# A change to a kernel

A Trainium2 kernel in Tile for eight cores. Each change is traced through the code before it is run; then its result is given, and at the end why.

## The inputs

From the reference program:

~~~python
D_MODEL = 1024
BATCH = 1
SEQ = 2048
DEPTH = 1
D_MIX = D_MODEL
ATTN_HEAD_DIM = 64
ATTN_HEADS = (D_MIX // 2) // ATTN_HEAD_DIM
ATTN_WIDTH = ATTN_HEADS * ATTN_HEAD_DIM
DILATED_PATTERNS = ((128, 1), (512, 4), (2048, 16))
ALIBI_MAX_BIAS = 8.0
HGRN_KEY_DIM = 128
HGRN_VAL_DIM = 128
HGRN_HEADS = (D_MIX - ATTN_WIDTH) // HGRN_VAL_DIM
HGRN_WIDTH = HGRN_HEADS * HGRN_VAL_DIM
HGRN_FDIM = HGRN_HEADS * HGRN_KEY_DIM
HGRN_CHUNK = 64
IN_SPLITS = (ATTN_WIDTH, ATTN_WIDTH, ATTN_WIDTH, HGRN_FDIM, HGRN_FDIM, HGRN_FDIM, HGRN_WIDTH, HGRN_WIDTH)
D_IN = 3 * ATTN_WIDTH + 3 * HGRN_FDIM + 2 * HGRN_WIDTH
N_EXPERTS = 16
CAPACITY_FACTOR = 2
D_FF_EXPERT = D_MODEL
NORM_EPS = 1e-6
NEG_INF = -1e30
kernel_name = "hybrid_dilated_attn_hgrn2_ecmoe"
_drawn_inputs = setup_float32
def setup_float32(seed: int = 0) -> dict:
    key = jax.random.key(0)
    ks = jax.random.split(key, 16)
    f32 = jnp.float32
    nrm = lambda k, shape, fan_in: jax.random.normal(k, shape, f32) * (fan_in ** -0.5)
    gain = lambda k, shape: 1.0 + 0.02 * jax.random.normal(k, shape, f32)
    return {
        "x": jax.random.normal(ks[0], (BATCH, SEQ, D_MODEL), f32),
        "norm1_w": gain(ks[1], (DEPTH, D_MODEL)),
        "w_in": nrm(ks[2], (DEPTH, D_MODEL, D_IN), D_MODEL),
        "attn_q_norm_w": gain(ks[3], (DEPTH, ATTN_HEAD_DIM)),
        "attn_k_norm_w": gain(ks[4], (DEPTH, ATTN_HEAD_DIM)),
        "hgrn_lb_fwd": 1.0 + 0.1 * jax.random.normal(ks[5], (DEPTH + 1, HGRN_FDIM), f32),
        "hgrn_lb_bwd": 1.0 + 0.1 * jax.random.normal(ks[6], (DEPTH + 1, HGRN_FDIM), f32),
        "hgrn_out_norm_w": gain(ks[7], (DEPTH, HGRN_VAL_DIM)),
        "w_out": nrm(ks[8], (DEPTH, D_MIX, D_MODEL), D_MIX),
        "norm2_w": gain(ks[9], (DEPTH, D_MODEL)),
        "w_router": nrm(ks[10], (DEPTH, D_MODEL, N_EXPERTS), D_MODEL),
        "w_expert_gate": nrm(ks[11], (DEPTH, N_EXPERTS, D_MODEL, D_FF_EXPERT), D_MODEL),
        "w_expert_up": nrm(ks[12], (DEPTH, N_EXPERTS, D_MODEL, D_FF_EXPERT), D_MODEL),
        "w_expert_down": nrm(ks[13], (DEPTH, N_EXPERTS, D_FF_EXPERT, D_MODEL), D_FF_EXPERT),
    }
def setup_float32(seed=0):
    import zlib
    import numpy as np
    out = dict(_drawn_inputs(seed))
    spreads = {}
    factors = {'norm1_w': 3.321,
     'attn_q_norm_w': 8.0,
     'attn_k_norm_w': 8.0,
     'hgrn_lb_fwd': 8.0,
     'hgrn_lb_bwd': 8.0,
     'hgrn_out_norm_w': 4.904,
     'norm2_w': 3.984}
    for name, (base, spread) in spreads.items():
        noise = np.random.default_rng([zlib.crc32(name.encode()), seed]).standard_normal(out[name].shape)
        drawn = base * np.exp(spread * noise) if base else spread * noise
        out[name] = jnp.asarray(drawn.astype(out[name].dtype))
    for name, factor in factors.items():
        out[name] = (out[name] * factor).astype(out[name].dtype)
    return out
def setup_inputs():
    return {k: jnp.asarray(v).astype(jnp.bfloat16) for k, v in setup_float32(0).items()}
~~~

## The kernel

This version passes the check below. Parts that the changes do not touch are left out, as marked.

~~~python
import concourse.bass as bass
import concourse.tile as tile
from concourse import mybir
from concourse.kernels.custom_comms import mesh
F32 = mybir.dt.float32
BF = mybir.dt.bfloat16
HF = mybir.dt.float16
I32 = mybir.dt.int32
U32 = mybir.dt.uint32
AF = mybir.ActivationFunctionType
OP = mybir.AluOpType
AX = mybir.AxisListType
ALL = [list(range(8))]
EPS = 1e-6
S = 2048
NB = 16
KC = 8
def _dbg(tc, name, ap):
    return None
def input_shard_spec():
    ax = ("core_a", "core_b", "hbm")
    return {
        "w_expert_gate": (None, ax, None, None),
        "w_expert_up": (None, ax, None, None),
        "w_expert_down": (None, ax, None, None),
    }
def kernel(tc, ins, outs):
# ... lines 28 to 32 left out
    es = contextlib.ExitStack()
    with es:
# ... lines 35 to 43 left out
        def pA(name="pa"):
            return psA.tile([128, 512], F32, name=name, tag="a")
        def pS(name="pss"):
            return psS.tile([128, 512], F32, name=name, tag="s")
        def pC(name="pcc"):
            return psC.tile([128, 512], F32, name=name, tag="c")
        onesb = const.tile([128, 128], BF, name="onesb")
        nc.gpsimd.memset(onesb[:], 1.0)
        onesh = const.tile([128, 128], HF, name="onesh")
        nc.gpsimd.memset(onesh[:], 1.0)
        identb = const.tile([128, 128], BF, name="identb")
        nc.gpsimd.affine_select(out=identb[:], in_=onesb[:], pattern=[[-1, 128]], compare_op=OP.is_equal,
                                fill=0.0, base=0, channel_multiplier=1)
        ijh = const.tile([128, 2, 128], HF, name="ijh")
# ... lines 58 to 62 left out
        permh = const.tile([128, 128], HF, name="permh")
        nc.vector.tensor_copy(permh[:], ijh[:, bass.ds(par, 1), :].rearrange("p a b -> p (a b)"))
        mhalf = const.tile([128, 1], F32, name="mhalf")
        nc.gpsimd.memset(mhalf[:], -0.5)
        epst = const.tile([128, 1], F32, name="epst")
        nc.gpsimd.memset(epst[:], EPS)
        slt = const.tile([128, 8], F32, name="slt")
        for i in range(8):
            nc.gpsimd.memset(slt[:, i:i + 1], 2.0 ** (-(i + 1)))
        slope = const.tile([128, 1], F32, name="slope")
# ... lines 73 to 76 left out
        def load_x(j):
            t = xpool.tile([128, 1024], BF, name="xt", tag="xt")
            blk = par * (15 - 2 * j) + j
            nc.sync.dma_start(out=t[:], in_=x[0, bass.ds(blk * 128, 128), :])
            return t
        n1 = const.tile([128, KC], BF, name="n1")
        w_in = ins["w_in"]
        wraw = {}
        def load_w(name, off, n, eng):
            t = wts.tile([128, KC, n], BF, name="wr_" + name)
            src = w_in[0].rearrange("(k p) c -> p k c", p=128)
            eng.dma_start(out=t[:], in_=src[:, :, bass.ds(off, n)])
            wraw[name] = t
        xts = [load_x(0), load_x(1)]
        with nc.allow_non_contiguous_dma(reason="small"):
# ... lines 92 to 98 left out
        lbt = const.tile([128, 2], BF, name="lbt")
        lbr = const.tile([128, 2, 2], BF, name="lbr")
        wqk = const.tile([128, 2], BF, name="wqk")
        won = const.tile([128, 1], BF, name="won")
        with nc.allow_non_contiguous_dma(reason="small"):
# ... lines 104 to 109 left out
        wqkf = const.tile([128, 1], F32, name="wqkf")
        nc.vector.tensor_scalar(wqkf[0:64], wqk[0:64, 0:1], 0.125, None, OP.mult)
        nc.vector.tensor_copy(wqkf[64:128], wqk[64:128, 0:1])
        n1f = const.tile([128, KC], F32, name="n1f")
        nc.vector.tensor_copy(n1f[:], n1[:])
        wqkh = wts.tile([128, KC, 128], HF, name="wqkh")
        wvh = wts.tile([128, KC, 128], HF, name="wvh")
# ... lines 117 to 128 left out
        oml = const.tile([128, 1], F32, name="oml")
        lbd = const.tile([128, 1], F32, name="lbd")
# ... lines 131 to 133 left out
        omlh = const.tile([128, 2], F32, name="omlh")
        nc.vector.tensor_scalar(omlh[:, 0:1], oml[:], -0.5, None, OP.mult)
        nc.vector.tensor_scalar(omlh[:, 1:2], oml[:], 0.5, None, OP.mult)
        fb = const.tile([128, 1], F32, name="fb")
        nc.vector.tensor_scalar(fb[:], oml[:], -0.5, 1.0, OP.mult, OP.add)
        bpool = mp
        dist = bpool.tile([128, 256], F32, name="dist")
        nc.gpsimd.iota(dist[:], pattern=[[1, 256]], base=-64, channel_multiplier=-1, allow_small_or_imprecise_dtypes=True)
        dneg = bpool.tile([128, 256], F32, name="dneg")
# ... lines 143 to 149 left out
        for d in (1, 4, 16):
            b = bpool.tile([128, 256], BF, name=f"bias{d}")
            nc.vector.tensor_scalar(b[:], dneg[:], slope[:], float(d), OP.mult, OP.mult)
            bias[d] = b
        mask = bpool.tile([128, 576], HF, name="mask")
# ... lines 155 to 157 left out
        for l in range(7):
            B = 1 << l
# ... lines 160 to 167 left out
        wout = woutp.tile([128, 8, 1024], BF, name="wout")
        wgt = wts.tile([128, KC, 512], BF, name="wgt")
        wrt = woutp.tile([128, KC, 16], BF, name="wrt")
        n2b = woutp.tile([128, 1024], BF, name="n2b")
        xo = woutp.tile([128, 2, 1024], BF, name="xo")
        wex = {}
        def late_loads():
            nc.sync.dma_start(out=xo[:], in_=x[0, bass.ds(pid * 256, 256), :].rearrange("(t p) d -> p t d", p=128))
            nc.sync.dma_start(out=wgt[:], in_=w_in[0].rearrange("(k p) c -> p k c", p=128)[:, :, 3584:4096])
            nc.sync.dma_start(out=wout[:], in_=ins["w_out"][0].rearrange("(k p) c -> p k c", p=128))
            nc.sync.dma_start(out=wrt[:], in_=ins["w_router"][0].rearrange("(k p) c -> p k c", p=128))
            nc.sync.dma_start(out=n2b[:], in_=ins["norm2_w"][0:1, :].to_broadcast([128, 1024]))
        def load_expert(pool, e, nm):
            t = pool.tile([128, KC, 1024], BF, name=f"we_{nm}{e}")
            nc.sync.dma_start(out=t[:], in_=ins["w_expert_" + nm][0, e].rearrange("(k p) c -> p k c", p=128))
            wex[nm, e] = t
        act = mp
        hT = wts.tile([128, KC, S], HF, name="hT")
        ss = const.tile([128, NB], F32, name="ss")
        rr = const.tile([128, NB], F32, name="rr")
        hpool = pr_.enter_context(tc.sbuf_pool(name="hpool", bufs=3, side="right"))
        sqj = longp.tile([128, 1024], BF, name="sqj")
        def normalise(xt_, sscol, rcol, dst):
            nc.scalar.activation(sqj[:], xt_[:], AF.Square, accum_out=sscol)
            nc.vector.tensor_scalar(rcol, sscol, 1.0 / 1024, EPS, OP.mult, OP.add)
            nc.gpsimd.tensor_tensor(rcol, rcol, mhalf[:], OP.pow)
            nc.vector.tensor_scalar(dst, xt_[:], rcol, None, OP.mult)
        def transpose_block(h, dst, perm, eng):
            pt = psA.tile([128, KC, 128], HF, name="ptr", tag="a")
            for kc in range(KC):
                nc.tensor.transpose(pt[:, kc, :], h[:, kc * 128:(kc + 1) * 128], perm)
            if eng == 0:
                nc.scalar.activation(dst, pt[:], AF.Copy)
            else:
                nc.vector.tensor_copy(dst, pt[:])
        for j in range(NB):
# ... lines 204 to 206 left out
            h = hpool.tile([128, 1024], HF, name="h", tag="h")
            normalise(xt_, ss[:, j:j + 1], rr[:, j:j + 1], h[:])
            transpose_block(h, hT[:, :, j * 128:(j + 1) * 128], permh[:], 1 if j % 4 != 3 else 0)
        late_loads()
        kT = act.tile([128, S], HF, name="kT")
        qT = act.tile([128, S], HF, name="qT")
        vT = act.tile([128, S], HF, name="vT")
# ... lines 214 to 218 left out
        bones = const.tile([128, 128], BF, name="bones")
# ... lines 220 to 223 left out
        qh = hg.tile([128, S], HF, name="qh")
        qp = hg.tile([128, S], HF, name="qp")
        kh = hg.tile([128, S], HF, name="kh")
        fl = [hg.tile([128, S >> l], F32, name=f"f{l}") for l in range(8)]
        vh = hg.tile([128, NB, 128], HF, name="vh")
        tmp = pr_.enter_context(tc.sbuf_pool(name="tmp", bufs=2, side="right"))
        def proj(w, c):
            p = pA("pproj")
            for kc in range(KC):
                nc.tensor.matmul(p[:], w[:, kc, :], hT[:, kc, c * 512:(c + 1) * 512], start=(kc == 0), stop=(kc == KC - 1))
            return p
        for c in range(4):
            cs = slice(c * 512, (c + 1) * 512)
            p = proj(wfh, c)
            th = tmp.tile([128, 512], F32, name="th", tag="th")
            nc.scalar.activation(th[:], p[:], AF.Tanh, scale=0.5)
            nc.vector.tensor_scalar(kh[:, cs], th[:], omlh[:, 0:1], omlh[:, 1:2], OP.mult, OP.add)
            nc.vector.tensor_scalar(fl[0][:, cs], th[:], omlh[:, 1:2], fb[:], OP.mult, OP.add)
            p = proj(whq, c)
            nc.scalar.activation(qh[:, cs], p[:], AF.Silu)
            nc.vector.tensor_tensor(qp[:, cs], qh[:, cs], fl[0][:, cs], OP.mult)
            pv = pA("pv")
            for jj in range(4):
                j = 4 * c + jj
                for kc in range(KC):
                    nc.tensor.matmul(pv[:, jj * 128:(jj + 1) * 128], hT[:, kc, j * 128:(j + 1) * 128], whi[:, kc, :],
                                     start=(kc == 0), stop=(kc == KC - 1))
            nc.scalar.activation(vh[:, 4 * c:4 * c + 4, :].rearrange("p a b -> p (a b)"), pv[:], AF.Copy)
            for l in range(7):
                w = 512 >> l
                src = fl[l][:, c * w:(c + 1) * w].rearrange("p (b two) -> p b two", two=2)
                nc.vector.tensor_tensor(fl[l + 1][:, c * (w // 2):(c + 1) * (w // 2)], src[:, :, 0], src[:, :, 1], OP.mult)
            p = proj(wqkh, c)
            sq = tmp.tile([128, 512], BF, name="sq", tag="sq")
            nc.scalar.activation(sq[:], p[:], AF.Square)
            pm = pS("pms")
            nc.tensor.matmul(pm[:], bones[:], sq[:], start=True, stop=True)
            rq = tmp.tile([128, 512], F32, name="rq", tag="rq")
            nc.scalar.activation(rq[:], pm[:], AF.Ln, bias=epst[:])
            nc.scalar.activation(rq[:], rq[:], AF.Exp, scale=-0.5)
            nc.vector.scalar_tensor_tensor(qT[0:64, cs], p[0:64, :], wqkf[0:64], rq[0:64, :], OP.mult, OP.mult)
            nc.vector.scalar_tensor_tensor(kT[0:64, cs], p[64:128, :], wqkf[64:128], rq[64:128, :], OP.mult, OP.mult)
            p = proj(wvh, c)
            nc.scalar.activation(vT[0:64, cs], p[0:64, :], AF.Copy)
        _dbg(tc, "qT", qT[:])
        _dbg(tc, "kT", kT[:])
# ... lines 270 to 272 left out
        hTo = wts.tile([128, KC, 256], HF, name="hTo")
        sso = longp.tile([128, 2], F32, name="sso")
        rro = longp.tile([128, 2], F32, name="rro")
        for t in range(2):
            h = hpool.tile([128, 1024], HF, name="h", tag="h")
# ... lines 278 to 280 left out
        for kc in range(KC):
            nc.vector.tensor_scalar(wgh[:, kc, :], wgt[:, kc, :], n1f[:, kc:kc + 1], None, OP.mult)
        sg = longp.tile([128, 4, 256], HF, name="sg")
        for g2 in range(2):
            p = pA("pg")
            for u in range(2):
                hh = g2 * 2 + u
                for kc in range(KC):
                    nc.tensor.matmul(p[:, u * 256:(u + 1) * 256], wgh[:, kc, hh * 128:(hh + 1) * 128], hTo[:, kc, :],
                                     start=(kc == 0), stop=(kc == KC - 1))
            nc.scalar.activation(sg[:, 2 * g2:2 * g2 + 2, :].rearrange("p a b -> p (a b)"), p[:], AF.Silu)
        pr_.close()
        wpool = es.enter_context(tc.sbuf_pool(name="wpool", bufs=1, side="right", reuse_waits="tile"))
        for e_, nm_ in ((0, "gate"), (0, "up"), (0, "down"), (1, "gate")):
            load_expert(wpool, e_, nm_)
        vd = {}
        vpool = mp
        for d in (1, 4, 16):
            vd[d] = vpool.tile([128, NB, 66], HF, name=f"v{d}")
            vv = vT[:].rearrange("p (l r) -> p r l", r=d)
            npr = NB // d
            for g in range(2):
                pt = psA.tile([128, 8, 128], HF, name="pvt", tag="a")
                for i in range(8):
# ... lines 305 to 308 left out
        sbA = longp.tile([128, 8, 256], BF, name="sbA")
        stf = hg.tile([128, 128], F32, name="stf")
        nc.vector.memset(stf[:], 0.0)
        spool = mid.enter_context(tc.sbuf_pool(name="spool", bufs=3))
        atp = mid.enter_context(tc.sbuf_pool(name="atp", bufs=5))
        sth = spool.tile([128, 128], BF, name="sth", tag="sth")
        nc.vector.memset(sth[:], 0.0)
        for c4 in range(4):
            pas = []
            for cc in range(4):
                c = c4 * 4 + cc
                ts_ = slice(c * 128, (c + 1) * 128)
                pa = pA("pAa")
                nc.tensor.matmul(pa[:, 0:128], kh[:, ts_], qh[:, ts_], start=True, stop=True, skip_group_check=True)
                pas.append(pa)
            p6 = pS("p6")
            for l in range(7):
                B = 1 << l
                for cc in range(4):
                    c = c4 * 4 + cc
                    ts_ = slice(c * 128, (c + 1) * 128)
                    qv = qp[:, ts_].rearrange("p (b two t) -> p b two t", two=2, t=B)[:, :, 1, :]
                    if l < 6:
                        o = pas[cc][:, 128 + 64 * l:192 + 64 * l].rearrange("p (b t) -> p b t", t=B)
                        nc.tensor.matmul(o, kh[:, ts_], qv, start=False, stop=True, skip_group_check=True)
                    else:
                        o = p6[:, 64 * cc:64 * cc + 64].rearrange("p (b t) -> p b t", t=B)
                        nc.tensor.matmul(o, kh[:, ts_], qv, start=(cc == 0), stop=True, skip_group_check=True)
                qs = slice(c4 * 512, (c4 + 1) * 512)
                qv = qp[:, qs].rearrange("p (b two t) -> p b two t", two=2, t=B)[:, :, 1, :]
                kv = kh[:, qs].rearrange("p (b two t) -> p b two t", two=2, t=B)[:, :, 0, :]
                nblk = 512 // (2 * B)
                w = 512 >> l
                fv = fl[l][:, c4 * w:(c4 + 1) * w].rearrange("p (b two) -> p b two", two=2)
                nc.vector.tensor_tensor(qv, qv, fv[:, :, 0:1].to_broadcast([128, nblk, B]), OP.mult)
                nc.gpsimd.tensor_tensor(kv, kv, fv[:, :, 1:2].to_broadcast([128, nblk, B]), OP.mult)
            at6 = atp.tile([128, 4, 64], HF, name="at6", tag="at6")
            nc.vector.tensor_tensor(at6[:], p6[:, 0:256].rearrange("p (c t) -> p c t", t=64),
                                    mask[:, 512:576].rearrange("p (o t) -> p o t", o=1).to_broadcast([128, 4, 64]), OP.mult)
            pkt = psA.tile([128, 4, 128], HF, name="pkt", tag="a")
# ... lines 349 to 351 left out
            ktk = atp.tile([128, 4, 128], HF, name="ktk", tag="ktk", bufs=2)
            nc.scalar.activation(ktk[:], pkt[:], AF.Copy)
            for cc in range(4):
                c = c4 * 4 + cc
                ts_ = slice(c * 128, (c + 1) * 128)
                at = atp.tile([128, 512], HF, name="at", tag="at")
                nc.vector.tensor_tensor(at[:], pas[cc][:], mask[:, 0:512], OP.mult)
                po = pC("po")
                nc.tensor.matmul(po[:, 0:128], vh[:, c, :], at[:, 0:128], start=True, stop=False, skip_group_check=True)
                for l in range(6):
                    B = 1 << l
                    o = po[:, 0:128].rearrange("p (b two t) -> p b two t", two=2, t=B)[:, :, 1, :]
                    nc.tensor.matmul(o, vh[:, c, :], at[:, 128 + 64 * l:192 + 64 * l].rearrange("p (b t) -> p b t", t=B),
                                     start=False, stop=False, skip_group_check=True)
                nc.tensor.matmul(po[:, 64:128], vh[:, c, :], at6[:, cc, :], start=False, stop=False, skip_group_check=True)
                nc.tensor.matmul(po[:, 0:128], sth[:], qp[:, ts_], start=False, stop=True, skip_group_check=True)
                pos = par * (7 - 2 * (c // 2)) + c // 2
                hh = (c % 2) * 128
                nc.scalar.activation(sbA[:, bass.ds(pos, 1), hh:hh + 128].rearrange("p a b -> p (a b)"), po[:, 0:128], AF.Copy)
                if c < NB - 1:
                    pu = pS("pu")
                    nc.tensor.matmul(pu[:, 0:128], ktk[:, cc, :], vh[:, c, :], start=True, stop=True)
                    nc.vector.scalar_tensor_tensor(stf[:], stf[:], fl[7][:, c:c + 1], pu[:, 0:128], OP.mult, OP.add)
                    sth = spool.tile([128, 128], BF, name="sth", tag="sth")
                    nc.gpsimd.tensor_copy(sth[:], stf[:])
        _dbg(tc, "sbA", sbA[:])
        ghA = longp.tile([128, 8, 256], BF, name="ghA")
        mesh.tile_mesh_alltoall_device(tc, ghA[:], sbA[:], replica_groups=ALL)
        def sub(t, d, r, a, b):
            return t[:].rearrange("p (l r) -> p r l", r=d)[:, r, a:b]
        tiles = {}
        for d in (1, 4, 16):
            L = S // d
# ... lines 385 to 393 left out
        for d in (16, 4, 1):
            mx[d] = mpool.tile([128, NB], BF, name=f"mx{d}")
# ... lines 396 to 426 left out
        it = mpool.tile([128, 128], F32, name="it")
        nc.vector.memset(it[:], 1.0)
        e1 = mpool.tile([128, 16], BF, name="e1")
        bs1 = mpool.tile([128, 256], BF, name="bs1")
# ... lines 431 to 435 left out
        bs4 = mpool.tile([128, 256], BF, name="bs4")
# ... lines 437 to 441 left out
        e1f = mpool.tile([128, 16], F32, name="e1f")
        nc.vector.tensor_reduce(e1f[:], identb[:].rearrange("p (b r) -> p r b", r=16), AX.X, OP.add)
        nc.vector.tensor_copy(e1[:], e1f[:])
        e4 = mpool.tile([128, 4], BF, name="e4")
        e4f = mpool.tile([128, 4], F32, name="e4f")
        nc.vector.tensor_reduce(e4f[:], identb[:].rearrange("p (b r) -> p r b", r=4), AX.X, OP.add)
        nc.vector.tensor_copy(e4[:], e4f[:])
        r1 = mpool.tile([128, 16, 16], BF, name="r1")
        nc.vector.tensor_tensor(r1[:], mx[1][:].rearrange("p (j o) -> p j o", o=1).to_broadcast([128, 16, 16]),
                                e1[:].rearrange("p (o r) -> p o r", o=1).to_broadcast([128, 16, 16]), OP.mult)
        r4 = mpool.tile([128, 4, 4, 4], BF, name="r4")
# ... lines 453 to 463 left out
        mj = mpool.tile([128, 16], F32, name="mj")
        nc.vector.tensor_tensor(mj[:], pj[:, 0:16], mx[16][:], OP.max)
        mz = mpool.tile([128, 16, 128], BF, name="mz")
# ... lines 467 to 475 left out
        num = act.tile([128, S], F32, name="num")
        ptp = mid.enter_context(tc.sbuf_pool(name="ptp", bufs=4))
        first = True
        for d in (16, 4, 1):
# ... lines 480 to 482 left out
            started = {}
            def flush(ci, d=d):
                nonlocal first
                p = acc.pop(ci)
# ... lines 487 to 501 left out
            while i < NB:
# ... lines 503 to 522 left out
                pt = ptp.tile([128, 512], HF, name="pt", tag="pt")
                nc.scalar.activation(pt[:, 0:off], ps[:, 0:off], AF.Exp)
                for gi, ti in enumerate(grp):
                    r, nn, lo, hi, c0 = tl[ti]
                    L = S // d
                    a = lo
                    while a < hi:
# ... lines 530 to 538 left out
                        nc.tensor.matmul(acc[ci][0:65, cc0:cc0 + b - a], vd[d][:, ti, 0:65],
                                         pt[:, offs[gi] + a - lo:offs[gi] + b - lo], start=st, stop=True, skip_group_check=True)
                        a = b
                    for ci in sorted(acc):
                        end = (ci + 1) * 512
                        if d == 1:
                            last = min(NB - 1, 4 * ci + 4)
                        else:
                            last = 4 * ci + 3
                        if ti >= last:
                            flush(ci)
        rden = mpool.tile([128, S], BF, name="rden")
        nc.scalar.activation(num[64:65, :], num[64:65, :], AF.Ln)
        nc.gpsimd.memset(rden[:], 0.0)
        nc.scalar.activation(rden[64:65, :], num[64:65, :], AF.Exp, scale=-1.0)
        sbB = longp.tile([64, 8, 256], BF, name="sbB")
        for c in range(4):
            pr = pA("pden")
            nc.tensor.matmul(pr[:], onesb[:], rden[:, c * 512:(c + 1) * 512], start=True, stop=True)
            for u in range(2):
                j = 2 * c + u
                pos = par * (7 - 2 * j) + j
                nc.vector.tensor_tensor(sbB[:, bass.ds(pos, 1), :].rearrange("p a b -> p (a b)"),
                                        num[0:64, j * 256:(j + 1) * 256], pr[0:64, u * 256:(u + 1) * 256], OP.mult)
        _dbg(tc, "sbB", sbB[:])
        ghB = longp.tile([64, 8, 256], BF, name="ghB")
        mesh.tile_mesh_alltoall_device(tc, ghB[:], sbB[:], replica_groups=ALL)
        mid.close()
        tl_ = es.enter_context(tc.sbuf_pool(name="tl", bufs=1, reuse_waits="tile"))
        tmp = es.enter_context(tc.sbuf_pool(name="tmp2", bufs=2, reuse_waits="tile"))
        load_expert(tl_, 1, "up")
        load_expert(tl_, 1, "down")
        mxs = es.enter_context(contextlib.ExitStack())
        mxp = mxs.enter_context(tc.sbuf_pool(name="mxp", bufs=1, reuse_waits="tile"))
        mixT = mxp.tile([128, 8, 256], HF, name="mixT")
        gA = ghA[:].rearrange("p (h two) t -> p h two t", two=2)
        oS = mxp.tile([128, 4, 256], F32, name="oS")
        nc.vector.tensor_tensor(oS[:], gA[:, :, 0, :], gA[:, :, 1, ::-1], OP.add)
        sqo = mxp.tile([128, 4, 256], BF, name="sqo")
        nc.scalar.activation(sqo[:], oS[:], AF.Square)
        ones128 = tl_.tile([128, 128], BF, name="ones128")
        nc.gpsimd.memset(ones128[:], 1.0 / 128)
        wonf = tl_.tile([128, 1], F32, name="wonf")
        nc.vector.tensor_copy(wonf[:], won[:])
        ro = mxp.tile([128, 4, 256], F32, name="ro")
        for u in range(2):
            p = pA("pmo")
            nc.tensor.matmul(p[:], ones128[:], sqo[:, 2 * u:2 * u + 2, :].rearrange("p a b -> p (a b)"), start=True, stop=True)
            rv = ro[:, 2 * u:2 * u + 2, :].rearrange("p a b -> p (a b)")
            nc.scalar.activation(rv, p[:], AF.Ln, bias=epst[:])
            nc.scalar.activation(rv, rv, AF.Exp, scale=-0.5)
        nc.vector.scalar_tensor_tensor(oS[:], oS[:], wonf[:], ro[:], OP.mult, OP.mult)
        nc.vector.tensor_tensor(mixT[:, 4:8, :], oS[:], sg[:], OP.mult)
        gB = ghB[:].rearrange("p (h two) t -> p h two t", two=2)
        nc.vector.tensor_copy(mixT[0:64, 0:4, :], gB[:, :, 0, :])
        nc.vector.tensor_copy(mixT[64:128, 0:4, :], gB[:, :, 1, ::-1])
        _dbg(tc, "mixT", mixT[:])
        x1 = tl_.tile([128, 2, 1024], F32, name="x1")
        h2 = tl_.tile([128, 2, 1024], HF, name="h2")
        for t in range(2):
            for dh in range(2):
                p = pA("pop")
                for mc in range(8):
                    nc.tensor.matmul(p[:], mixT[:, mc, t * 128:(t + 1) * 128], wout[:, mc, dh * 512:(dh + 1) * 512],
                                     start=(mc == 0), stop=(mc == 7))
                nc.vector.tensor_tensor(x1[:, t, dh * 512:(dh + 1) * 512], p[:], xo[:, t, dh * 512:(dh + 1) * 512], OP.add)
            ssx = tl_.tile([128, 1], F32, name=f"ssx{t}")
            nc.scalar.activation(sqj[:], x1[:, t, :], AF.Square, accum_out=ssx[:])
            nc.vector.tensor_scalar(ssx[:], ssx[:], 1.0 / 1024, EPS, OP.mult, OP.add)
            nc.gpsimd.tensor_tensor(ssx[:], ssx[:], mhalf[:], OP.pow)
            nc.vector.scalar_tensor_tensor(h2[:, t, :], x1[:, t, :], ssx[:], n2b[:], OP.mult, OP.mult)
        _dbg(tc, "x1", x1[:])
        hall = nc.dram_tensor("hall", [S, 1024], HF)
        h2T = mxp.tile([128, KC, 256], HF, name="h2T")
        for t in range(2):
            transpose_block(h2[:, t, :], h2T[:, :, t * 128:(t + 1) * 128], identh, 1)
        pl = pA("pl")
        for t in range(2):
            for kc in range(KC):
# ... lines 618 to 620 left out
        lmx = tl_.tile([128, 2], F32, name="lmx")
        nc.vector.tensor_reduce(lmx[:], lg, AX.X, OP.max)
        aff = tl_.tile([128, 2, 16], F32, name="aff")
        nc.vector.tensor_tensor(aff[:], lg, lmx[:].rearrange("p (t o) -> p t o", o=1).to_broadcast([128, 2, 16]), OP.subtract)
        nc.scalar.activation(aff[:], aff[:], AF.Exp)
        lsm = tl_.tile([128, 2], F32, name="lsm")
        nc.vector.tensor_reduce(lsm[:], aff[:], AX.X, OP.add)
        nc.vector.reciprocal(lsm[:], lsm[:])
        nc.vector.tensor_tensor(aff[:], aff[:], lsm[:].rearrange("p (t o) -> p t o", o=1).to_broadcast([128, 2, 16]), OP.mult)
        affA = tl_.tile([128, 8, 32], F32, name="affA")
        mesh.tile_mesh_allgather_device(tc, affA[:], aff[:].rearrange("p t e -> p (t e)"), "R p f -> S p R f", replica_groups=ALL)
        mesh.tile_mesh_allgather_device(tc, hall[:, :], h2[:], "R p t d -> S (R t p) d", replica_groups=ALL)
        _dbg(tc, "aff", aff[:])
        mxs.close()
        av = tl_.tile([128, 2, 16], F32, name="av")
        nc.vector.tensor_copy(av[:].rearrange("p e j -> p j e"),
                              affA[:].rearrange("p r (t e) -> p (r t) e", e=16)[:, :, bass.ds(pid * 2, 2)])
        lo = tl_.tile([128, 2], F32, name="lo")
        nc.vector.memset(lo[:], 0.0)
        iok = tl_.tile([128, 16], F32, name="iok")
        nc.gpsimd.iota(iok[:], pattern=[[1, 16]], base=0, channel_multiplier=0, allow_small_or_imprecise_dtypes=True)
        thr = tl_.tile([128, 2, 16], F32, name="thr")
        cmp = tl_.tile([128, 2, 16, 16], BF, name="cmp")
        cntp = tl_.tile([128, 2, 16], BF, name="cntp")
        ge = tl_.tile([128, 2, 16], F32, name="ge")
        nge = tl_.tile([128, 2], F32, name="nge")
        NP = 6
        for ps_ in range(NP):
            step = 16.0 ** (-(ps_ + 1))
            for e in range(2):
                nc.vector.tensor_scalar(thr[:, e, :], iok[:], step, lo[:, e:e + 1], OP.mult, OP.add)
                nc.vector.tensor_tensor(cmp[:, e], av[:, e:e + 1, :].to_broadcast([128, 16, 16]),
                                        thr[:, e, :].rearrange("p (k o) -> p k o", o=1).to_broadcast([128, 16, 16]), OP.is_ge)
            with nc.allow_low_precision(reason="small integers"):
                nc.vector.tensor_reduce(cntp[:], cmp[:], AX.X, OP.add)
            pc = pA("pcnt")
            nc.tensor.matmul(pc[:, 0:32], onesb[:], cntp[:].rearrange("p e k -> p (e k)"), start=True, stop=True)
            nc.vector.tensor_scalar(ge[:], pc[:, 0:32].rearrange("p (e k) -> p e k", e=2), 255.5, None, OP.is_ge)
            nc.vector.tensor_reduce(nge[:], ge[:], AX.X, OP.add)
            nc.vector.tensor_scalar(nge[:], nge[:], -1.0, step, OP.add, OP.mult)
            nc.vector.tensor_tensor(lo[:], lo[:], nge[:], OP.add)
        hi = tl_.tile([128, 2], F32, name="hi")
        nc.vector.tensor_scalar(hi[:], lo[:], 16.0 ** (-NP), None, OP.add)
        sel = tl_.tile([128, 2, 2, 16], BF, name="sel")
        low = tl_.tile([128, 2, 16], BF, name="low")
        for e in range(2):
            nc.vector.tensor_scalar(sel[:, 0, e, :], av[:, e, :], hi[:, e:e + 1], None, OP.is_ge)
            nc.vector.tensor_scalar(low[:, e, :], av[:, e, :], lo[:, e:e + 1], None, OP.is_ge)
        nc.vector.tensor_tensor(sel[:, 1], low[:], sel[:, 0], OP.subtract)
        ut = tl_.tile([128, 128], BF, name="ut")
        nc.gpsimd.affine_select(out=ut[:], in_=onesb[:], pattern=[[1, 128]], compare_op=OP.is_gt, fill=0.0, base=0,
                                channel_multiplier=-1)
        zer = tl_.tile([128, 16], F32, name="zer")
        nc.vector.memset(zer[:], 0.0)
        def prefix(src, nm):
            pp = pA("ppre")
            nc.tensor.matmul(pp[:, 0:32], ut[:], src, start=True, stop=True)
            nc.tensor.matmul(pp[:, 32:64], onesb[:], src, start=True, stop=True)
            tot = tl_.tile([128, 2, 16], F32, name="tot" + nm)
            nc.vector.tensor_copy(tot[:].rearrange("p e j -> p (e j)"), pp[:, 32:64])
            inc = tl_.tile([128, 2, 16], F32, name="inc" + nm)
            for e in range(2):
                nc.vector.tensor_tensor_scan(inc[:, e, :], tot[:, e, :], zer[:], 0.0, OP.add, OP.add)
            pos = tl_.tile([128, 2, 16], F32, name="pos" + nm)
            nc.vector.tensor_tensor(pos[:], inc[:], tot[:], OP.subtract)
            nc.vector.tensor_tensor(pos[:], pos[:], pp[:, 0:32].rearrange("p (e j) -> p e j", e=2), OP.add)
            return pos, inc
        posb, _ = prefix(sel[:, 1].rearrange("p e j -> p (e j)"), "b")
        _, inca = prefix(sel[:, 0].rearrange("p e j -> p (e j)"), "a")
        room = tl_.tile([128, 2], F32, name="room")
        nc.vector.tensor_scalar(room[:], inca[:, :, 15], -1.0, 256.0, OP.mult, OP.add)
        keep = tl_.tile([128, 2, 16], BF, name="keep")
        for e in range(2):
            nc.vector.tensor_scalar(keep[:, e, :], posb[:, e, :], room[:, e:e + 1], None, OP.is_lt)
        nc.vector.tensor_tensor(keep[:], keep[:], sel[:, 1], OP.mult)
        nc.vector.tensor_tensor(keep[:], keep[:], sel[:, 0], OP.add)
        pos, _ = prefix(keep[:].rearrange("p e j -> p (e j)"), "k")
        nkeep = tl_.tile([128, 2, 16], F32, name="nkeep")
        nc.vector.tensor_scalar(nkeep[:], keep[:], -1000.0, 1000.0, OP.mult, OP.add)
        nc.vector.tensor_tensor(pos[:], pos[:], nkeep[:], OP.add)
        _dbg(tc, "pos", pos[:])
        pay = tl_.tile([128, 2, 16, 4], BF, name="pay")
        nc.gpsimd.iota(pay[:, :, :, 0], pattern=[[0, 2], [1, 16]], base=0, channel_multiplier=0, allow_small_or_imprecise_dtypes=True)
        nc.gpsimd.iota(pay[:, :, :, 1], pattern=[[0, 2], [0, 16]], base=0, channel_multiplier=1, allow_small_or_imprecise_dtypes=True)
        nc.vector.tensor_copy(pay[:, :, :, 2], av[:])
        nc.vector.tensor_tensor(pay[:, :, :, 3], av[:], pay[:, :, :, 2], OP.subtract)
        io256 = tl_.tile([128, 256], HF, name="io256")
        nc.gpsimd.iota(io256[:], pattern=[[1, 256]], base=0, channel_multiplier=0, allow_small_or_imprecise_dtypes=True)
        ohp = es.enter_context(tc.sbuf_pool(name="ohp", bufs=4, reuse_waits="tile"))
        idx = tl_.tile([128, 2, 2], U32, name="idx")
        gate = tl_.tile([128, 2, 2], F32, name="gate")
        pay_s = tl_.tile([128, 2, 2, 4], F32, name="pay_s")
        for e in range(2):
            pi0 = pA("pi0")
            pi1 = pA("pi1")
            for j in range(16):
                oh = ohp.tile([128, 256], BF, name="oh", tag="oh")
                nc.vector.tensor_scalar(oh[:], io256[:], pos[:, e, j:j + 1], None, OP.is_equal)
                nc.tensor.matmul(pi0[:, 0:4], oh[:, 0:128], pay[:, e, j, :], start=(j == 0), stop=(j == 15))
                nc.tensor.matmul(pi1[:, 0:4], oh[:, 128:256], pay[:, e, j, :], start=(j == 0), stop=(j == 15))
            for hf, pi in ((0, pi0), (1, pi1)):
                nc.vector.tensor_copy(pay_s[:, e, hf, :], pi[:, 0:4])
                nc.vector.scalar_tensor_tensor(idx[:, e, hf:hf + 1], pay_s[:, e, hf, 0:1], 128.0, pay_s[:, e, hf, 1:2], OP.mult, OP.add)
                nc.vector.tensor_tensor(gate[:, e, hf:hf + 1], pay_s[:, e, hf, 2:3], pay_s[:, e, hf, 3:4], OP.add)
        _dbg(tc, "idx", idx[:])
        _dbg(tc, "gate", gate[:])
        part = [nc.dram_tensor(f"part{i}", [S, 512], BF) for i in range(2)]
        zt = tl_.tile([128, 2048], BF, name="zt")
        nc.gpsimd.memset(zt[:], 0.0)
        for i in range(2):
            for u in range(4):
                nc.scalar.dma_start(out=part[i][u * 512:(u + 1) * 512, :].rearrange("(p a) d -> p (a d)", p=128), in_=zt[:])
        gp = es.enter_context(tc.sbuf_pool(name="gp", bufs=2, reuse_waits="tile"))
        xg = {}
        for e in range(2):
            for hf in range(2):
                t = gp.tile([128, 1024], HF, name=f"xg{e}{hf}", tag=f"xg{e}{hf}", bufs=1)
                nc.gpsimd.indirect_dma_start(t[:], None, hall[:, :], bass.IndirectOffsetOnAxis(ap=idx[:, e, hf:hf + 1], axis=0))
                xg[e, hf] = t
        hid = {}
        for e in range(2):
            xTe = gp.tile([128, KC, 256], HF, name="xTe", tag="xTe")
            for hf in range(2):
                transpose_block(xg[e, hf], xTe[:, :, hf * 128:(hf + 1) * 128], identh, hf)
            hd = gp.tile([128, KC, 256], BF, name="hd", tag="hd")
            hid[e] = hd
            for f in range(8):
                p = pA("pgu")
                for u, nm in enumerate(("gate", "up")):
                    for kc in range(KC):
                        nc.tensor.matmul(p[:, u * 256:(u + 1) * 256], wex[nm, e][:, kc, f * 128:(f + 1) * 128], xTe[:, kc, :],
                                         start=(kc == 0), stop=(kc == KC - 1))
                sl = tmp.tile([128, 256], BF, name="sl", tag="sl")
                nc.scalar.activation(sl[:], p[:, 0:256], AF.Silu)
                nc.vector.tensor_tensor(hd[:, f, :], sl[:], p[:, 256:512], OP.mult)
        rsd = [nc.dram_tensor(f"rsd{i}", [256, 512], BF) for i in range(2)]
        fin = nc.dram_tensor("fin", [2, S, 512], BF)
        for dh in range(2):
            for e in range(2):
                for hf in range(2):
                    p = pA("py")
                    for f in range(8):
                        nc.tensor.matmul(p[:], hid[e][:, f, hf * 128:(hf + 1) * 128], wex["down", e][:, f, dh * 512:(dh + 1) * 512],
                                         start=(f == 0), stop=(f == 7))
                    y = gp.tile([128, 512], BF, name="y", tag="y", bufs=4)
                    nc.scalar.activation(y[:], p[:], AF.Copy, scale=gate[:, e, hf:hf + 1])
                    kw = dict(compute_op=OP.add) if e == 1 else {}
                    nc.gpsimd.indirect_dma_start(part[dh][:, :], bass.IndirectOffsetOnAxis(ap=idx[:, e, hf:hf + 1], axis=0), y[:], None, **kw)
            mesh.tile_mesh_reducescatter_device(tc, rsd[dh][:, :], part[dh][:, :], "R (S a) d -> S a d", replica_groups=ALL)
            rs = gp.tile([128, 2, 512], BF, name="rs", tag="rs")
            nc.sync.dma_start(out=rs[:], in_=rsd[dh][:, :].rearrange("(t p) d -> p t d", p=128))
            ob = gp.tile([128, 2, 512], BF, name="ob", tag="ob")
            nc.vector.tensor_tensor(ob[:], rs[:], x1[:, :, dh * 512:(dh + 1) * 512], OP.add)
            mesh.tile_mesh_allgather_device(tc, fin[dh, :, :], ob[:], "R p t d -> S (R t p) d", replica_groups=ALL)
            nc.sync.dma_start(out=outs[0][0, :, dh * 512:(dh + 1) * 512], in_=fin[dh, :, :])
~~~

## The check

Each version is built for the chip and then run in the instruction-level simulator with its race detector on. The run must end, and the outputs must be finite and agree with the reference within bounds. A version can fail by a data race, a semaphore race, a deadlock, NaN or inf, wrong values, a read of memory that it has not written, or a refusal by the build. The simulator fills memory that was never written with NaN and refuses most reads of bytes that still belong to an earlier tile. Tile gives a tile its slot at its first write; tiles of one tag take their slots in the order in which the code first writes them, while other ready work may be reordered; a deadlock over slots is found when the kernel is built. The race detector takes semaphore waits and drains, with what follows from them, as order. Queue order serves between TensorE's matmuls and transposes, except in the row-tile case below; on another engine it does not order a compute instruction's write after an earlier compute instruction's read, whatever the distance. It also counts as data races, when nothing orders them, two engines on one PSUM bank and 32-partition quadrant, reads included; two matmuls from different row tiles of one tiling mode into one bank and quadrant; and two Pool instructions in which different Q7 cores both read or both write the same 16 partitions, the cores being counted from each operand's start partition. A wait on an engine's compute instruction covers its earlier compute instructions. Most reads of SBUF or PSUM bytes last written under another tensor's name are refused, padding included.

## Change 1, to the kernel above

~~~diff
--- before.py
+++ after.py
@@ -632,6 +632,12 @@
         mesh.tile_mesh_allgather_device(tc, hall[:, :], h2[:], "R p t d -> S (R t p) d", replica_groups=ALL)
         _dbg(tc, "aff", aff[:])
         mxs.close()
+        part = [nc.dram_tensor(f"part{i}", [S, 512], BF) for i in range(2)]
+        zt = tl_.tile([128, 2048], BF, name="zt")
+        nc.gpsimd.memset(zt[:], 0.0)
+        for i in range(2):
+            for u in range(4):
+                nc.scalar.dma_start(out=part[i][u * 512:(u + 1) * 512, :].rearrange("(p a) d -> p (a d)", p=128), in_=zt[:])
         av = tl_.tile([128, 2, 16], F32, name="av")
         nc.vector.tensor_copy(av[:].rearrange("p e j -> p j e"),
                               affA[:].rearrange("p r (t e) -> p (r t) e", e=16)[:, :, bass.ds(pid * 2, 2)])
@@ -699,37 +705,37 @@
         nc.vector.tensor_scalar(nkeep[:], keep[:], -1000.0, 1000.0, OP.mult, OP.add)
         nc.vector.tensor_tensor(pos[:], pos[:], nkeep[:], OP.add)
         _dbg(tc, "pos", pos[:])
-        pay = tl_.tile([128, 2, 16, 4], BF, name="pay")
+        pay = tl_.tile([128, 2, 16, 5], BF, name="pay")
         nc.gpsimd.iota(pay[:, :, :, 0], pattern=[[0, 2], [1, 16]], base=0, channel_multiplier=0, allow_small_or_imprecise_dtypes=True)
         nc.gpsimd.iota(pay[:, :, :, 1], pattern=[[0, 2], [0, 16]], base=0, channel_multiplier=1, allow_small_or_imprecise_dtypes=True)
+        nc.gpsimd.iota(pay[:, :, :, 4].rearrange("p e (a b) -> p e a b", b=2), pattern=[[0, 2], [1, 8], [0, 2]], base=0, channel_multiplier=0,
+                       allow_small_or_imprecise_dtypes=True)
         nc.vector.tensor_copy(pay[:, :, :, 2], av[:])
         nc.vector.tensor_tensor(pay[:, :, :, 3], av[:], pay[:, :, :, 2], OP.subtract)
         io256 = tl_.tile([128, 256], HF, name="io256")
         nc.gpsimd.iota(io256[:], pattern=[[1, 256]], base=0, channel_multiplier=0, allow_small_or_imprecise_dtypes=True)
         ohp = es.enter_context(tc.sbuf_pool(name="ohp", bufs=4, reuse_waits="tile"))
         idx = tl_.tile([128, 2, 2], U32, name="idx")
+        idxs = tl_.tile([128, 2, 2], U32, name="idxs")
         gate = tl_.tile([128, 2, 2], F32, name="gate")
-        pay_s = tl_.tile([128, 2, 2, 4], F32, name="pay_s")
+        pay_s = tl_.tile([128, 2, 2, 5], F32, name="pay_s")
         for e in range(2):
             pi0 = pA("pi0")
             pi1 = pA("pi1")
             for j in range(16):
                 oh = ohp.tile([128, 256], BF, name="oh", tag="oh")
                 nc.vector.tensor_scalar(oh[:], io256[:], pos[:, e, j:j + 1], None, OP.is_equal)
-                nc.tensor.matmul(pi0[:, 0:4], oh[:, 0:128], pay[:, e, j, :], start=(j == 0), stop=(j == 15))
-                nc.tensor.matmul(pi1[:, 0:4], oh[:, 128:256], pay[:, e, j, :], start=(j == 0), stop=(j == 15))
+                nc.tensor.matmul(pi0[:, 0:5], oh[:, 0:128], pay[:, e, j, :], start=(j == 0), stop=(j == 15))
+                nc.tensor.matmul(pi1[:, 0:5], oh[:, 128:256], pay[:, e, j, :], start=(j == 0), stop=(j == 15))
             for hf, pi in ((0, pi0), (1, pi1)):
-                nc.vector.tensor_copy(pay_s[:, e, hf, :], pi[:, 0:4])
+                nc.vector.tensor_copy(pay_s[:, e, hf, :], pi[:, 0:5])
                 nc.vector.scalar_tensor_tensor(idx[:, e, hf:hf + 1], pay_s[:, e, hf, 0:1], 128.0, pay_s[:, e, hf, 1:2], OP.mult, OP.add)
                 nc.vector.tensor_tensor(gate[:, e, hf:hf + 1], pay_s[:, e, hf, 2:3], pay_s[:, e, hf, 3:4], OP.add)
+        tix = tl_.tile([128, 2, 2], F32, name="tix")
+        nc.vector.scalar_tensor_tensor(tix[:], pay_s[:, :, :, 4], 254.0, pay_s[:, :, :, 0], OP.mult, OP.add)
+        nc.vector.scalar_tensor_tensor(idxs[:], pay_s[:, :, :, 1], 2.0, tix[:], OP.mult, OP.add)
         _dbg(tc, "idx", idx[:])
         _dbg(tc, "gate", gate[:])
-        part = [nc.dram_tensor(f"part{i}", [S, 512], BF) for i in range(2)]
-        zt = tl_.tile([128, 2048], BF, name="zt")
-        nc.gpsimd.memset(zt[:], 0.0)
-        for i in range(2):
-            for u in range(4):
-                nc.scalar.dma_start(out=part[i][u * 512:(u + 1) * 512, :].rearrange("(p a) d -> p (a d)", p=128), in_=zt[:])
         gp = es.enter_context(tc.sbuf_pool(name="gp", bufs=2, reuse_waits="tile"))
         xg = {}
         for e in range(2):
@@ -738,7 +744,7 @@
                 nc.gpsimd.indirect_dma_start(t[:], None, hall[:, :], bass.IndirectOffsetOnAxis(ap=idx[:, e, hf:hf + 1], axis=0))
                 xg[e, hf] = t
         hid = {}
-        for e in range(2):
+        def gate_up(e):
             xTe = gp.tile([128, KC, 256], HF, name="xTe", tag="xTe")
             for hf in range(2):
                 transpose_block(xg[e, hf], xTe[:, :, hf * 128:(hf + 1) * 128], identh, hf)
@@ -753,23 +759,46 @@
                 sl = tmp.tile([128, 256], BF, name="sl", tag="sl")
                 nc.scalar.activation(sl[:], p[:, 0:256], AF.Silu)
                 nc.vector.tensor_tensor(hd[:, f, :], sl[:], p[:, 256:512], OP.mult)
-        rsd = [nc.dram_tensor(f"rsd{i}", [256, 512], BF) for i in range(2)]
-        fin = nc.dram_tensor("fin", [2, S, 512], BF)
-        for dh in range(2):
-            for e in range(2):
-                for hf in range(2):
-                    p = pA("py")
-                    for f in range(8):
-                        nc.tensor.matmul(p[:], hid[e][:, f, hf * 128:(hf + 1) * 128], wex["down", e][:, f, dh * 512:(dh + 1) * 512],
-                                         start=(f == 0), stop=(f == 7))
-                    y = gp.tile([128, 512], BF, name="y", tag="y", bufs=4)
-                    nc.scalar.activation(y[:], p[:], AF.Copy, scale=gate[:, e, hf:hf + 1])
-                    kw = dict(compute_op=OP.add) if e == 1 else {}
-                    nc.gpsimd.indirect_dma_start(part[dh][:, :], bass.IndirectOffsetOnAxis(ap=idx[:, e, hf:hf + 1], axis=0), y[:], None, **kw)
-            mesh.tile_mesh_reducescatter_device(tc, rsd[dh][:, :], part[dh][:, :], "R (S a) d -> S a d", replica_groups=ALL)
-            rs = gp.tile([128, 2, 512], BF, name="rs", tag="rs")
-            nc.sync.dma_start(out=rs[:], in_=rsd[dh][:, :].rearrange("(t p) d -> p t d", p=128))
+        def down(e, dh):
+            prev = None
+            for hf in range(2):
+                p = pS("py")
+                for f in range(8):
+                    nc.tensor.matmul(p[:], hid[e][:, f, hf * 128:(hf + 1) * 128], wex["down", e][:, f, dh * 512:(dh + 1) * 512],
+                                     start=(f == 0), stop=(f == 7))
+                y = gp.tile([128, 512], BF, name="y", tag="y", bufs=4)
+                nc.scalar.activation(y[:], p[:], AF.Copy, scale=gate[:, e, hf:hf + 1])
+                kw = dict(compute_op=OP.add) if e == 1 else {}
+                ins_ = nc.gpsimd.indirect_dma_start(part[dh][:, :], bass.IndirectOffsetOnAxis(ap=idxs[:, e, hf:hf + 1], axis=0),
+                                                    y[:], None, **kw)
+                if prev is not None:
+                    tc.declare_no_dep(ins_.ins, prev.ins, reason="the two halves of one expert's list hold different tokens")
+                prev = ins_
+        def exchange(dh):
+            rcv = gp.tile([128, 8, 1024], BF, name="rcv", tag="rcv", bufs=2)
+            mesh.tile_mesh_alltoall_device(tc, rcv[:], part[dh][:, :].rearrange("(s p t) d -> (s p) (t d)", p=128, t=2),
+                                           "R (S p) e -> S p R e", replica_groups=ALL)
+            return rcv
+        def combine(dh, rcv):
             ob = gp.tile([128, 2, 512], BF, name="ob", tag="ob")
-            nc.vector.tensor_tensor(ob[:], rs[:], x1[:, :, dh * 512:(dh + 1) * 512], OP.add)
-            mesh.tile_mesh_allgather_device(tc, fin[dh, :, :], ob[:], "R p t d -> S (R t p) d", replica_groups=ALL)
-            nc.sync.dma_start(out=outs[0][0, :, dh * 512:(dh + 1) * 512], in_=fin[dh, :, :])
+            for t in range(2):
+                p = pC("pcomb")
+                for r in range(8):
+                    nc.tensor.matmul(p[:], identb[:], rcv[:, r, t * 512:(t + 1) * 512], start=(r == 0), stop=(r == 7))
+                nc.vector.tensor_tensor(ob[:, t, :], p[:], x1[:, t, dh * 512:(dh + 1) * 512], OP.add)
+            fin = gp.tile([128, 8, 1024], BF, name="fin", tag="fin", bufs=2)
+            mesh.tile_mesh_allgather_device(tc, fin[:], ob[:].rearrange("p t d -> p (t d)"), "R p f -> S p R f", replica_groups=ALL)
+            for t in range(2):
+                nc.sync.dma_start(
+                    out=outs[0][0, :, dh * 512:(dh + 1) * 512].rearrange("(r t p) d -> t p r d", t=2, p=128)[t],
+                    in_=fin[:, :, t * 512:(t + 1) * 512])
+        gate_up(0)
+        down(0, 0)
+        down(0, 1)
+        gate_up(1)
+        down(1, 0)
+        r0 = exchange(0)
+        down(1, 1)
+        r1 = exchange(1)
+        combine(0, r0)
+        combine(1, r1)
~~~

### Trace

1. The diff, hunk by hunk.
 - Hunk 1 moves `part`, `zt` and the eight zero-fill DMAs on the Activation queue up to just after `mxs.close()`.
 - Hunk 2 widens `pay` and `pay_s` from 4 to 5 columns. It adds an iota into column 4, adds `idxs` and `tix`, and makes the matmuls into `pi0`/`pi1` write 5 columns. The old zero-fill goes.
 - Hunk 3 turns the expert loop into `gate_up(e)`.
 - Hunk 4 replaces the reduce-scatter tail with `down`, `exchange` and `combine`. It adds tags `rcv` and `fin` in pool `gp`, each [128, 8, 1024] BF with `bufs=2`. Tag `rs` and DRAM tensors `rsd` and `fin` go. `py` moves to `pS`, `pcomb` uses `pC`, and a `declare_no_dep` is placed between scatters.

2. Zero-fill move. `nc.gpsimd.memset(zt[:], 0.0)` is still followed by the DMAs that read `zt`. `part[i]` has 2048 rows; four slices of 512 rows, each (128 x 4) rows of 512, cover them all. Does any scatter come first in the code? The first is in `down(0, 0)`, far below, so writer order in the code is unchanged.

3. Is the new column right? `pay[:, :, :, 4].rearrange("p e (a b) -> p e a b", b=2)` with pattern `[[0, 2], [1, 8], [0, 2]]` gives floor(j/2). For j = 0, 7, 15 it is 0, 3, 7, exact in BF. Then `tix` = 254·floor(j/2) + j: 0 for j = 0, 769 for j = 7, 1793 for j = 15. With s = floor(j/2) and t = j mod 2 that is 256s + t. `idxs` adds 2p, so the row is 256s + 2p + t. For j = 15, p = 127 it is 2047, the last row. All values are exact in fp32, and the U32 result is written the way `idx` is. The two inputs of each instruction start at partition 0, so they share a quadrant.

4. Does the layout match the reader? `part[dh][:, :].rearrange("(s p t) d -> (s p) (t d)", p=128, t=2)` reads row 256s + 2p + t at partition p, columns t·512 onward. Strides merge: t steps 512 elements and d has 512. `x1[:, t, :]` holds token 256·pid + 128t + p, which is j = 2·pid + t at partition p. The same token reaches the same place, so the permutation agrees. The gather still uses `idx` = 128j + p against `hall` in "(R t p)" order.

5. Are scatter rows unique? `room` is 256 minus the number at or above `hi`, and `keep` takes that many of the low group, so 256 slots hold 256 different tokens. Two halves of one expert therefore write disjoint rows, which supports the declared reason. For e = 1 the adds must follow e = 0's writes; `prev` starts at `None` in each `down` call, so no declaration covers that pair. How the dependency tracker keeps several writers after a declared non-dependency is not visible in the printed lines, so no fault is taken from it.

6. PSUM. `py` is one [128, 512] F32 tile, one bank, under tag `s`; `pcomb` is one bank under tag `c`. Each is written by a complete start-to-stop group (f = 0..7, r = 0..7) and then read by one engine. The tile is released before its slot is reused. The pools themselves are opened in left-out lines; `pA` is still used at the end, and for `pS` and `pC` no printed close names their pools. `identb` is BF and lives in `const`, so `nc.tensor.matmul(p[:], identb[:], rcv[:, r, ...])` has equal operand dtypes and yields a plain sum in fp32.

7. Space in SBUF. `gp` is opened from `es` and lives to the end. `rcv` is 8·1024·2 = 16384 bytes per partition per slot, 32768 for two; `fin` is the same. `rs`, 2·2048 = 4096, leaves. The growth is 61440 bytes. Is there room for it? Per partition, summing tags:
 - `gp`: four `xg` tags of 2048 = 8192; `xTe` 2·4096 = 8192; `hd` 8192; `y` 4·1024 = 4096; `ob` 4096; `rcv` 32768; `fin` 32768. Sum 98304.
 - `wpool`, from `es`: four expert matrices of 16384 = 65536. Running total 163840.
 - `tl_`, from `es`: `up` and `down` of expert 1, 32768; `x1` 8192; `h2` 4096; `zt` 4096. Sum 49152. Running total 212992.

8. The Trainium skill's SBUF page gives 224 KiB active per partition, about 208 KiB after the DMA-descriptor scratch. 208 KiB is 212992 bytes, which step 7 has already reached. Still to add are `ohp` 4·512 = 2048, `tmp2` 2·512 = 1024, `affA` 1024, `cmp` 1024 and the small `tl_` tiles.

9. Does a pool close free that much? Only `pr_`, `mid` and `mxs` are closed in the printed lines, and all of them before `gp` opens. `longp` serves `ghB` and `sqj` after `mid.close()`, so it is likely not in `mid`: `sqj` 2048, `sg` 2048, `sbA`, `ghA`, `sbB`, `ghB` 4096 each, 20480 in all. `woutp` serves `wout` and `xo` after it too: 16384 + 256 + 2048 + 4096 = 22784. With these, 212992 + 5120 + 20480 + 22784 = 261376 bytes, before `const` and the small tiles. Even the raw 224 KiB, 229376, is exceeded.

10. Is the sum itself credible against the version that passes? Taking off 61440 leaves 199936, plus a few KiB of small tiles and `const`: a little under 212992. By this sum the old kernel fits with only several KiB spare, so the sum is consistent with the version that passes. Could distinct tags share bytes inside `gp`? Without `offset=`, slots are shared only by tiles of one tag. `rcv` and `fin` are separate tags with an explicit `bufs=2`, so the four 16 KiB slots are distinct.

11. Remaining places. The output DMAs read `fin[:, :, t * 512:(t + 1) * 512]` into `"(r t p) d -> t p r d"`, with partitions on the leading dim and contiguous 512-element runs, so shapes agree. The all-to-all pattern argument is of the same form as the other mesh calls, though its body is not printed.

12. Weighing. The index algebra, layout and PSUM use agree. The open points are the tracker's handling of `declare_no_dep` and the pools' left-out openings, both only possible. The space shortfall of about 48 KiB or more is certain on every schedule and comes while the kernel is built, before any race could be seen. The forecast is that the build refuses the kernel for lack of SBUF when pool `gp` is placed.

Verdict before the run: the build refuses it (chance of passing: 6 in 100).

### Result

The version was refused by the build.

~~~text
ValueError: Not enough space for pool "gp" with 96 kb per partition, max_allocated=0 in MemoryType.SB. There was 42.1875 kb per partition left
Pool allocated at kernel.py:830
~~~

## Trying a fix

Step 7 found it: its 98304 bytes for `gp` are the message's 96 kb, against 42.1875 kb left. The 64 kb of `rcv` and `fin` must find other bytes; four finished expert matrices of `wpool` have exactly their shape and dtype, while smaller `bufs` cannot suffice.

~~~diff
--- before.py
+++ after.py
@@ -776,5 +776,5 @@
                 prev = ins_
         def exchange(dh):
-            rcv = gp.tile([128, 8, 1024], BF, name="rcv", tag="rcv", bufs=2)
+            rcv = wex[("gate", "up")[dh], 0]
             mesh.tile_mesh_alltoall_device(tc, rcv[:], part[dh][:, :].rearrange("(s p t) d -> (s p) (t d)", p=128, t=2),
                                            "R (S p) e -> S p R e", replica_groups=ALL)
@@ -787,5 +787,5 @@
                     nc.tensor.matmul(p[:], identb[:], rcv[:, r, t * 512:(t + 1) * 512], start=(r == 0), stop=(r == 7))
                 nc.vector.tensor_tensor(ob[:, t, :], p[:], x1[:, t, dh * 512:(dh + 1) * 512], OP.add)
-            fin = gp.tile([128, 8, 1024], BF, name="fin", tag="fin", bufs=2)
+            fin = wex[(("down", 0), ("gate", 1))[dh]]
             mesh.tile_mesh_allgather_device(tc, fin[:], ob[:].rearrange("p t d -> p (t d)"), "R p f -> S p R f", replica_groups=ALL)
             for t in range(2):
~~~

`gp` falls to 32 kb, below 42.1875. The matrices gate 0, up 0, down 0 and gate 1 have had their last matmul before the first exchange in the code, so each receive is an ordinary write after reads. The collectives must hold peers' writes until those reads end, which likely follows from their dependencies. The larger risk is one the build hid: `declare_no_dep` may lose the order of scatters against zero-fill, adds or exchange. Chance of passing: 66 in 100.

The patched version passed the check.

The pass confirms that `gp` fits without `rcv` and `fin`, and that the check accepts the four matrices as receive buffers; the patched version was not run on a chip. The patch cures the fault for the check and keeps every part of the change but the buffers' own space: a receive must now wait for the last matmul that reads its matrix. The run did not test the guess about how collectives hold peers back apart from the rest, and it rests on the bodies of the mesh calls, which are not printed.

## Why change 1 failed

A pool must fit beside every pool still open when it is placed, whether or not their tiles will be read again. Here `wpool` is entered on `es`, which keeps its four matrices, 64 KiB, to the end, and `rcv` and `fin` asked for another 64 KiB beside them. Before the change the eight-core results went through DRAM tensors, and only `rs`, 4096 bytes for its two slots, took part in `gp`, which then asked 36 KiB.

On a chip. The build refuses this version, so no program exists and nothing reaches a chip.

The trace in hindsight. The forecast of a refusal was right. Steps 7 to 9 decided it, and the growth of 61440 bytes in step 7 recounts. Step 12's "about 48 KiB or more" was a lower bound, since small tiles were left unsummed; the message gives 53.8125 KiB. Step 9 inferred that `woutp` and `longp` stay open, with their openings left out; the space that the message reports is consistent with that. The first result settles the doubt about space. The `declare_no_dep` question of step 5 was not reached by the refused version; the patched version keeps those lines and passed the check.

To carry over. When a change adds SBUF tiles or slots to a pool, multiply out every tag of the pool by its `bufs` and add it to the pools still open at that point, asking which of them hold data already past its last read.
